# A change to a kernel

A Trainium2 kernel in raw Bass. Each change is traced through the code before it is run; then its result is given, and at the end why.

## The inputs

From the reference program:

~~~python
D_MODEL = 1024
BATCH = 1
SEQ = 256
DEPTH = 2
HEAD_DIM = 64
N_FOX = 6
N_DSA = 5
N_SB = 5
N_IDX_HEADS = 8
IDX_DIM = 64
TOPK_MAX = 256
N_MEM = 256
N_CA_HEADS = 4
CA_HEAD_DIM = 128
D_FF = 2816
ROPE_THETA = 10000.0
Q_BLOCK = 128
NORM_EPS = 1e-6
N_BRANCH = 3
HALF_STEP = 0.5
FGATE_BIAS_OFFSET = 3.0
FOX_W = N_FOX * HEAD_DIM
DSA_W = N_DSA * HEAD_DIM
SB_W = N_SB * HEAD_DIM
CA_W = N_CA_HEADS * CA_HEAD_DIM
IN_SPLITS = (3 * FOX_W, N_FOX, 3 * DSA_W, N_IDX_HEADS * IDX_DIM, IDX_DIM, N_IDX_HEADS, 3 * SB_W, N_BRANCH * D_MODEL)
D_IN = 3 * FOX_W + N_FOX + 3 * DSA_W + N_IDX_HEADS * IDX_DIM + IDX_DIM + N_IDX_HEADS + 3 * SB_W + N_BRANCH * D_MODEL
MIX_WIDTH = D_MODEL
SSD_HEADS = 8
SSD_HEAD_DIM = 64
SSD_INNER = SSD_HEADS * SSD_HEAD_DIM
SSD_GROUPS = 2
SSD_STATE = 128
SSD_CONV = 4
SSD_CHUNK = 256
SSD_XBC = SSD_INNER + 2 * SSD_GROUPS * SSD_STATE
SC_HEADS = 4
SC_HEAD_DIM = 64
SC_WIDTH = SC_HEADS * SC_HEAD_DIM
SC_CONV = 3
NSA_HEADS = 4
NSA_HEAD_DIM = 64
def setup_inputs(seed=0):
    out = dict(first_inputs(seed))
    for name, value in second_inputs(seed + 1).items():
        if name != "x":
            out[name + "_2"] = value
    return out
def setup_inputs(seed=0):
    import zlib
    import numpy as np
    out = dict(_drawn_inputs(seed))
    spreads = {}
    factors = {'ca_norm': 6.855,
     'mem_norm': 6.093,
     'ssd_d_2': 5.052,
     'ssd_norm_w_2': 3.205,
     'cmp_k_pos_2': 64.0,
     'cmp_v_pos_2': 28.475,
     'ffn_norm_w_2': 3.147,
     'ffn_conv_b_2': 3.199,
     'final_norm_w_2': 8.691,
     'ffn2_norm': 3.374}
    for name, (base, spread) in spreads.items():
        noise = np.random.default_rng([zlib.crc32(name.encode()), seed]).standard_normal(out[name].shape)
        drawn = base * np.exp(spread * noise) if base else spread * noise
        out[name] = jnp.asarray(drawn.astype(out[name].dtype))
    for name, factor in factors.items():
        out[name] = (out[name] * factor).astype(out[name].dtype)
    return out
~~~

## The kernel

This version passes the check below. Parts that the changes do not touch are left out, as marked.

~~~python
import numpy as np
import concourse.bass as bass
from concourse import mybir
import itertools
from contextlib import ExitStack
F32 = mybir.dt.float32
I32 = mybir.dt.int32
ALU = mybir.AluOpType
ACT = mybir.ActivationFunctionType
AX = mybir.AxisListType
P = 128
D = 1024
S = 256
# ... lines 14 to 17 left out
N_FOX, N_DSA, N_SB, N_IDX = 6, 5, 5, 8
FOX_W, DSA_W, SB_W = N_FOX * HD, N_DSA * HD, N_SB * HD
CA_H, CA_W = 4, 512
# ... lines 21 to 28 left out
TRI = S + P
# ... lines 30 to 39 left out
SSD_H, SSD_W = 8, 512
# ... lines 41 to 47 left out
NSA_H = 4
# ... lines 49 to 97 left out
class Banks:
    def __init__(self, n, where):
        self.n, self.where, self.queue = n, where, [(b, None) for b in range(4)]
    def count(self, entries):
        for i in range(entries):
            b, last = self.queue[i]
            if isinstance(last, str):
# ... lines 105 to 111 stand in the diff
    def take(self, kind, releaser="dve_released"):
        b, _ = self.queue.pop(0)
        self.queue.append((b, releaser))
        self.where.setdefault(kind, []).append(b)
        return b
    def widen(self):
        self.queue[:0] = [(b, None) for b in range(4, 8)]
    def narrow(self):
        self.count(len(self.queue))
# ... lines 121 to 124 left out
        self.queue = [(b, r) for b, r in self.queue if b < 4]
# ... lines 126 to 128 left out
        self.queue = [(b, None) for b, _ in self.queue]
    def released(self, name="dve_released"):
        return self.n.value(name) + sum(r == name for _, r in self.queue)
def build(nc, io, out, plan, found):
# ... lines 133 to 135 left out
    with ctx:
        ctx.enter_context(nc.allow_non_contiguous_dma(reason="a few broadcast vectors"))
        def sb(name, shape, dt=F32):
            return ctx.enter_context(nc.sbuf_tensor(name, shape, dt))
# ... lines 140 to 152 left out
        gains = sb("gains", [P, 96])
        vecs2 = sb("vecs2", [P, DEPTH, 274])
        rows1 = sb("rows1", [P, P])
# ... lines 156 to 163 left out
        bank = [ctx.enter_context(nc.psum_tensor(f"bank{i}", [P, 512], F32)) for i in range(8)]
# ... lines 165 to 167 left out
        ident = K("ident")
# ... lines 169 to 197 left out
        nsc, npT = cw(T, 2 * NSA_H, S), cw(2 * NSA_H, TRI)
# ... lines 199 to 219 left out
        mT, cbT, xdt, zE = cg(SSD_H, TRI), cg(2, TRI), cg(T, SSD_W), cg(4, S)
# ... lines 221 to 248 left out
        sem = {name: ctx.enter_context(nc.semaphore(name)) for name in (
            [f"weights_in{r}" for r in range(RING)]
            + ["ident_in", "x_in0", "x_in1", "consts_in",
               "gains_in", "rows1_in", "rows2_in", "bcast_in",
               "positions_in", "mem_in",
               "down_used",
# ... lines 255 to 289 left out
        def seen(engine, kind):
            i = seen_at.get((engine, kind), 0)
            seen_at[engine, kind] = i + 1
            return bank[where[kind][i]]
# ... lines 294 to 311 left out
        SLOTS2C = [X2[2:4], X2[4:6], X2[6:8]]
# ... lines 313 to 315 left out
        EARLY = 4
# ... lines 317 to 328 stand in the diff
            return gains[:, 16 * i + 8 * l + c:16 * i + 8 * l + c + 1]
# ... lines 330 to 333 left out
        def tile_parts(tiles):
            parts = []
            for j, (_, _, cols) in enumerate(tiles):
# ... lines 337 to 359 left out
        class Loader:
# ... lines 361 to 375 left out
            def down(self, w, l, rows, order=None):
                slots = -(-rows // (2 * P))
                tail = slots - tail_of(slots)
                for k in range(slots):
                    r = self.slot(("down_used", 1) if k < tail else ("acc_done", 4 if k == tail else 0))
                    v = ring[r][:, :].rearrange("p (c n) -> p c n", n=D)
                    first = P * order[2 * k] if order else 2 * P * k
# ... lines 383 to 390 left out
            def first(self, w_gu, between):
                r = self.slot(("up_done", 2))
                v = ring[r][:, :].rearrange("p (c n) -> p c n", n=S)
                for half, done in enumerate(("first_in", f"weights_in{r}")):
                    for a, o in ((0, 0), (P, D_FF)):
                        self.sp.dma_start(v[:, 4 * half:4 * half + 4, a:a + P],
                                          w_gu[0, 512 * half:512 * half + 512, o:o + P]
                                          .rearrange("(c p) n -> p c n", p=P)).then_inc(sem[done], 16)
                    if half == 0:
                        between()
            def ffn_s(self, w_gu, w_down, l, between=None, early=EARLY_S):
                for f in range(early - EARLY_S if between else 0, N_F):
                    self.cols(w_gu, l, [(0, f * P, P), (P, f * P + D_FF, P)],
                              ("up_done", 2) if f < early else ("product_done", 7))
                    if between and f == RING - 1:
# ... lines 406 to 412 stand in the diff
                self.down_s(w_down, l, PASS2, ALONE)
# ... lines 414 to 503 left out
        class Slots:
            def __init__(self, n):
                self.n, self.g = n, 0
            def next(self, loads):
                r = self.g % RING
                self.g += 1
                name = f"weights_in{r}"
                self.r, self.loaded = r, (name, self.n(name, 16 * loads))
                return ring[r][:, :], (sem[name], self.loaded[1])
# ... lines 513 to 517 left out
        def _(pe):
            n = Counts()
            banks = Banks(n, where)
            slots = Slots(n)
            def free(kind, releaser="dve_released"):
                last = banks.oldest()
                if last:
                    pe.wait_ge(sem[last[0]], last[1])
                return bank[banks.take(kind, releaser)]
# ... lines 527 to 544 left out
            def norm_step(tile):
                two = two_norms[0]
                sums_at, factors_at = (0.5 if late[0] else 0), (1.5 if two else 1)
                if x_turned[0]:
                    sums_at, factors_at = 1, 1.5
                if tile == sums_at:
                    if x_turned[0]:
                        pe.wait_ge(sem["x_kept"], 4)
                    pe.wait_ge(sem["sums_ready"], n("sums_ready"))
                    for src, a in ((hT, 0), (a4, T)) if two else ((hT, 0),):
# ... lines 555 to 560 stand in the diff
                        n("rstd_done", 2)
                        pe.wait_ge(sem["rstd2_done"], n("rstd2_done"))
                    else:
                        pe.wait_ge(sem["rstd_done"], n("rstd_done"))
                    for src, a in ((rstd, 0), (rstd2, S)) if two else ((rstd, 0),):
                        for t in range(T):
                            mm = pe.matmul(bank[5][:, a + t * P:a + (t + 1) * P], src[:, t:t + 1].to_broadcast([P, P]),
                                           ident, start=True, stop=True)
                    mm.then_inc(sem["rstd_spread"], 1)
                    two_norms[0] = late[0] = x_turned[0] = False
            x_turned = [True]
# ... lines 572 to 575 left out
            class Down:
# ... lines 577 to 586 left out
                def load(self, s):
                    view, loaded = slots.next(2 if self.rows(2 * s + 1) < P else 1)
                    pe.wait_ge(*loaded)
# ... lines 590 to 610 left out
            def down(src, chunks, ready, last_rows=P):
                d = Down(src, range(chunks), last_rows)
                n_slots = -(-chunks // 2)
                first = 2 * (n_slots - tail_of(n_slots))
# ... lines 615 to 618 left out
            def proj(tiles_all):
                for i, tiles in enumerate(pairs(tiles_all)):
                    view, loaded = slots.next(len(tile_parts(tiles)))
                    view = view.rearrange("p (c n) -> p c n", n=S)
                    pe.wait_ge(*loaded)
# ... lines 624 to 630 left out
                            .then_inc(sem["proj_done"], 1)
                        norm_step(k)
            def tokens(loads, width, src, kind="proj_done", releaser="dve_released"):
                view, loaded = slots.next(loads)
                view = view.rearrange("p (c n) -> p c n", n=S)
                pe.wait_ge(*loaded)
                for t in range(T):
                    b = free(kind, releaser)
                    tok(b, t, view, width, src).then_inc(sem[kind], 1)
            def gate_tiles(count):
                for _ in range(count // 2):
                    view, loaded = slots.next(1)
                    view = view.rearrange("p (c n) -> p c n", n=S)
                    pe.wait_ge(*loaded)
# ... lines 645 to 682 left out
            def first_tiles(view, loaded):
# ... lines 684 to 695 left out
                pe.wait_ge(*loaded)
# ... lines 697 to 700 left out
                        if c == 6:
                            mm.then_inc(sem["up_done"], 1)
# ... lines 703 to 709 stand in the diff
                    if f == 0 and x_turned[0]:
                        first_tiles(view, loaded)
                        continue
                    pe.wait_ge(*loaded)
                    for half in range(2):
                        b = free("up_done")
                        up(b, view, half * P, P, xg, first=(f == 0 and half == 0), tile=2 * f + half)\
# ... lines 717 to 722 stand in the diff
                    i = len(sum_slots)
                    s1, s2, s3, s4 = sums_of(i, P, 4)
                    ra, rb, rc = (bank[k][:, 0:P] for k in SETS[f % 2])
                    b11, b12, b21, b22 = hT[:, 0:4, 0:P], hT[:, 0:4, P:S], hT[:, 4:8, 0:P], hT[:, 4:8, P:S]
                    t1, t2, t3, t4 = (Th[:, k, :, :] for k in range(4))
                    pe.wait_ge(sem["sums_made"], i + 1)
                    if f > early:
                        pe.wait_ge(sem["gu_ready"], gu0 + f - 1)
# ... lines 731 to 737 stand in the diff
                        between(f)
                down_s(PASS, lambda: pe.wait_ge(sem["gu_ready"], gu0 + N_F - 1))
                banks.all_free()
# ... lines 741 to 748 stand in the diff
                        mm = pe.matmul(out_, a[:, c, :], b_[:, c, :], start=(start and c == 0), stop=(c == 3),
                                       skip_group_check=True)
                    mm.then_inc(sem["product_done"], 1)
# ... lines 752 to 757 stand in the diff
                    for half in range(2 if f < 21 else 1):
                        b = free("up_done")
                        up(b, view, half * P, P, xg, first=(p == 0 and half == 0)).then_inc(sem["up_done"], 1)
# ... lines 761 to 767 stand in the diff
                    ra, rb, rc = (bank[k][:, 0:P] for k in SETS[1 - q % 2])
                    b11, b12, b21, b22 = hT[:, 0:4, 0:P], hT[:, 0:4, P:S], hT[:, 4:8, 0:P], hT[:, 4:8, P:S]
                    t1, t2, t3, t4 = (Th[:, k, :, :] for k in range(4))
                    pe.wait_ge(sem["sums_made"], i + 1)
                    if q == 1:
                        pe.wait_ge(sem["dve_released"], banks.released())
                    if q >= 2:
                        pe.wait_ge(sem["gate_ready"], gate0 + EARLY2 + q - 1)
                        pe.wait_ge(sem["snapped"], snap0 + 5 * (q - 1))
# ... lines 777 to 781 left out
                def read(tiles):
                    pe.wait_ge(sem["gate_ready"], gate0 + len(ORDER2) - tiles)
                    pe.wait_ge(sem["snapped"], snap0 + 5 * (last_ - tiles))
                down_s(PASS2, lambda: read(1), lambda: read(0), lambda: pe.wait_ge(sem["gu_ready"], gu0 + len(ORDER2)),
# ... lines 786 to 791 left out
            def down_s(passes, first_banks, second_banks=None, all_gu=None, alone=()):
                tg0, pairs_ = n.value("tg_ready"), passes[-1][-1] + 1
                for half in range(2):
# ... lines 795 to 798 left out
                    for js in passes:
                        view, _ = slots.next(2 + 2 * len(alone) if js == passes[-1] else 2)
                        a11, a12, a21, a22 = blocks_down(slots.r, len(js))
# ... lines 802 to 807 left out
                        def product(name, where_, part, k):
                            j = js[k]
                            moving = dict(P1=guT[:, 2 * j, 0:P], P2=guT[:, 2 * j + 1, 0:P], P3=guT[:, 2 * j + 1, P:S],
                                          P4=Tg[:, j, 3, :], P5=Tg[:, j, 0, :], P6=Tg[:, j, 1, :], P7=Tg[:, j, 2, :])[name]
                            for m in range(2):
                                mm = pe.matmul(bank[4 * half + where_][:, S * part + P * m:S * part + P * (m + 1)],
                                               stat[name][:, k, P * m:P * (m + 1)], moving,
                                               start=(j == 0 and part == 0 and m == 0), stop=(j == pairs_ - 1),
                                               skip_group_check=True)
                            return mm
# ... lines 818 to 858 left out
                            last[i].then_inc(sem["attn_done"], 1)
# ... lines 860 to 877 left out
                pe.matmul(b[:, S + 8:S + 16], incl, lf[:, 1, :], start=False, stop=True).then_inc(sem["attn_done"], 1)
            def spread_row(out_, h, p0, rows_, w, start, stop):
                return pe.matmul(out_, ident[p0:p0 + rows_, p0 + h:p0 + h + 1].to_broadcast([rows_, P]),
                                 lf_sums[p0:p0 + rows_, 0:w], start=start, stop=stop, skip_group_check=True)
            def attention1():
                pe.wait_ge(sem["dve_released"], banks.released() - T)
# ... lines 884 to 896 left out
                      .then_inc(sem["attn_done"], 1)
# ... lines 898 to 905 left out
                        .then_inc(sem["attn_done"], 1)
# ... lines 907 to 926 left out
                    pe.wait_ge(sem["act_released"], kept + 2 * i + 2)
# ... lines 928 to 931 left out
                        .then_inc(sem["attn_done"], 1)
# ... lines 933 to 943 left out
                    pe.wait_ge(sem["act_released"], kept + min(2 * i + 2, N_DSA))
# ... lines 945 to 948 left out
                        .then_inc(sem["attn_done"], 1)
                outputs_kept = banks.released()
                wide = banks.narrow()
                for m in range(C):
                    if m % 2 == 0:
                        view, loaded = slots.next(10)
                        view = view.rearrange("p (m k n) -> p m k n", m=2, k=C)
                        pe.wait_ge(*loaded)
# ... lines 957 to 960 left out
                    mm.then_inc(sem["proj_done"], 1)
                    if m == 0:
                        pe.wait_ge(sem["dve_released"], outputs_kept)
# ... lines 964 to 971 left out
                          .then_inc(sem["proj_done"], 1)
# ... lines 973 to 975 left out
            def memory():
                pe.wait_ge(sem["memg_ready"], n("memg_ready"))
                for j in range(2):
                    view, loaded = slots.next(1)
                    view = view.rearrange("p (c n) -> p c n", n=S)
                    pe.wait_ge(*loaded)
                    for i in range(2):
                        b = free("proj_done")
                        up(b, view, i * P, P, memG).then_inc(sem["proj_done"], 1)
# ... lines 985 to 987 left out
                for j in range(2):
                    view, loaded = slots.next(1)
                    view = view.rearrange("p (c n) -> p c n", n=S)
                    pe.wait_ge(*loaded)
                    for i in range(2):
                        b = free("proj_done")
                        up(b, view, i * P, P, hT).then_inc(sem["proj_done"], 1)
                queries = banks.released()
                for i in range(2):
                    pe.wait_ge(sem["dve_released"], queries - 2 + 2 * i)
# ... lines 998 to 1003 left out
                        mm.then_inc(sem["attn_done"], 1)
# ... lines 1005 to 1014 left out
                kept = banks.released("act_released") - CA_H
                for h in range(CA_H):
                    pe.wait_ge(sem["act_released"], kept + h + 1)
                    b = free("attn_done")
# ... lines 1019 to 1021 left out
                    mm.then_inc(sem["attn_done"], 1)
# ... lines 1023 to 1035 stand in the diff
                            b = free(kind, releaser)
                            up(b, view, j * P, P, xg if early else hT, first=(name == "sc" and i == 0),
                               tile=i if early else None)\
                                .then_inc(sem[kind], 1)
                            if early:
                                norm_step(i)
                def pair_heads(products):
                    bs = [free("attn_done") for _ in range(2)]
# ... lines 1044 to 1047 left out
                                mm.then_inc(sem["attn_done"], 1)
# ... lines 1049 to 1060 left out
                pe.wait_ge(sem["dve_released"], banks.released() - 2)
# ... lines 1062 to 1071 left out
                for half in range(2):
                    view, loaded = slots.next(2)
                    view = view.rearrange("p (j n) -> p j n", n=P)
                    pe.wait_ge(*loaded)
# ... lines 1076 to 1084 left out
                tiles_of(SLOTS2C[0:1])
                pe.wait_ge(sem["cmp_kept"], n("cmp_kept"))
                b = free("attn_done")
                pe.matmul(b[:, 0:32], cmpG, K("fold"), start=True, stop=True).then_inc(sem["attn_done"], 1)
                decay_sums()
                tiles_of(SLOTS2C[1:2])
                pe.wait_ge(sem["operand_ready"], n("operand_ready"))
                b = free("attn_done")
# ... lines 1093 to 1102 stand in the diff
                    for h in range(NSA_H):
                        a = (t * 2 + h // 2) * 16
# ... lines 1105 to 1107 left out
                            mm.then_inc(sem["attn_done"], 1)
                tiles_of(SLOTS2Z[0:1], "gate_done", "act_released")
# ... lines 1110 to 1114 left out
                    mm.then_inc(sem["attn_done"], 1)
# ... lines 1116 to 1120 left out
                      .then_inc(sem["attn_done"], 1)
# ... lines 1122 to 1127 left out
                                   for h in (2 * i, 2 * i + 1)]).then_inc(sem["attn_done"], 1)
                out_ = Down(yT, OUT2)
# ... lines 1130 to 1141 left out
                pe.wait_ge(sem["act_released"], banks.released("act_released"))
# ... lines 1143 to 1148 left out
                        .then_inc(sem["attn_done"], 1)
# ... lines 1150 to 1155 left out
                mm.then_inc(sem["attn_done"], 1)
# ... lines 1157 to 1163 left out
                mm.then_inc(sem["attn_done"], 1)
                out_.chunk(3)
                scaled = n.value("operand_ready")
                out_.tail(4, lambda k: (sem["operand_ready"], scaled + k - 3))
                n("operand_ready", 4)
            layer = [0]
            def keep_busy(products_):
                for _ in range(products_):
                    pe.matmul(bank[7][:, 0:S], b4[:, 0, 0:P], b4[:, 0, :], start=True, stop=True)
            def x_turn(half):
                pe.wait_ge(sem[f"x_in{half}"], 16)
                for k in (2 * half, 2 * half + 1):
                    for m in (2 * k, 2 * k + 1):
                        for t in range(T):
                            mm = pe.transpose(acc(m)[:, t * P:(t + 1) * P], x_in[:, t, m * P:(m + 1) * P], ident)
# ... lines 1179 to 1181 left out
            keep_busy(5)
            pe.wait_ge(sem["ident_in"], 16)
            pe.wait_ge(sem["gains_in"], 16)
# ... lines 1185 to 1194 stand in the diff
                if l == 0:
                    pe.wait_ge(sem["consts_in"], 16)
# ... lines 1197 to 1214 left out
                mm.then_inc(sem["attn_done"], 1)
# ... lines 1216 to 1240 left out
        def _(act):
# ... lines 1242 to 1256 left out
                       .then_inc(sem["act_released"], 1)
            def exps(*parts):
                act.wait_ge(sem["exp_in"], n("exp_in"))
                for v in parts:
                    ins = act.activation(v, v, ACT.Exp)
                ins.then_inc(sem["exp_out"], 1)
            def exps_less_max(p, t, heads, w):
                act.wait_ge(sem["exp_in"], n("exp_in"))
                for h in range(heads):
                    ins = act.activation(p[:, t, h, 0:w], p[:, t, h, 0:w], ACT.Exp, bias=neg_max[:, t, h:h + 1],
                                         accum_out=exp_sum[:, t, h:h + 1])
                ins.then_inc(sem["exp_out"], 1)
            def sigmoids(*parts):
                act.wait_ge(sem["sigmoid_in"], n("sigmoid_in"))
# ... lines 1271 to 1279 left out
                        act.wait_ge(sem["proj_done"], done)
# ... lines 1281 to 1289 left out
                n("proj_done", tiles)
                for _ in range(tiles):
                    seen("act", "proj_done")
            def not_kept(banks_):
                n("attn_done", banks_)
                for _ in range(banks_):
                    seen("act", "attn_done")
# ... lines 1297 to 1309 left out
                       .then_inc(sem["act_released"], 1)
            def ffn_s(between=None, early=EARLY_S):
# ... lines 1312 to 1320 left out
                for f in range(early, N_F):
# ... lines 1322 to 1324 left out
                    for k, (product, src) in enumerate(((1, ra), (2, rc), (3, ra), (5, ra))):
                        if k == 3:
                            silu(f - 1)
                        act.wait_ge(sem["product_done"], p0 + product)
# ... lines 1329 to 1333 left out
            def ffn2_s(l):
# ... lines 1335 to 1365 left out
                for p in range(EARLY2, len(ORDER2) + 1):
# ... lines 1367 to 1370 left out
                    def snap(k, product, src):
                        if p < len(ORDER2):
                            act.wait_ge(sem["product_done"], p0 + product)
# ... lines 1374 to 1388 left out
                    if p < len(ORDER2):
                        act.wait_ge(sem["product_done"], p0 + 7)
                        act.activation(b4[:, p % 4, 0:P], ra, ACT.Copy).then_inc(sem["snapped"], 1)
# ... lines 1392 to 1444 left out
            for l in range(DEPTH):
# ... lines 1446 to 1459 left out
                exps(zS[:, :, :])
                gate_tiles(6, 6)
                for t in range(T):
# ... lines 1463 to 1469 stand in the diff
                       .then_inc(sem["act_released"], 1)
                gate_tiles(18, 2)
                for t in range(T):
                    exps_less_max(sc, t, N_DSA, P * (t + 1))
# ... lines 1474 to 1488 left out
                                       ACT.Copy).then_inc(sem["act_released"], 1)
# ... lines 1490 to 1493 left out
            for l in range(DEPTH):
# ... lines 1495 to 1501 left out
                exps(anegs[:, :])
                exps_less_max(nsc, 0, 2 * NSA_H, P)
                act.wait_ge(sem["cmp_done"], n("cmp_done", 2))
# ... lines 1505 to 1516 stand in the diff
                    b = seen("act", "gate_done")
                    act.activation(zE[:, i, :], b[:, 0:S], ACT.Silu).then_inc(sem["act_released"], 1)
                turned(npT, range(2 * NSA_H), TRI)
# ... lines 1520 to 1523 left out
                       .then_inc(sem["act_released"], 1)
# ... lines 1525 to 1527 left out
            tiles = where["attn_done"]
            act.wait_ge(sem["rstd_done"], 2 + 7 * DEPTH)
            for half in range(2):
                act.wait_ge(sem["attn_done"], len(tiles) - 2 + 2 * half)
# ... lines 1532 to 1537 left out
        def _(pool):
# ... lines 1539 to 1552 left out
            def turned_sum(j):
                b11, b12, b21, b22 = guT[:, 2 * j, 0:P], guT[:, 2 * j, P:S], guT[:, 2 * j + 1, 0:P], guT[:, 2 * j + 1, P:S]
                t1, t2, t3, t4 = (Tg[:, j, k, :] for k in range(4))
# ... lines 1556 to 1560 left out
                pool.tensor_tensor(t4, b21, t2, ALU.subtract).then_inc(sem["tg_ready"], 1)
# ... lines 1562 to 1577 left out
            def ffn2_s(l):
                gu0, snap0 = n.value("gu_ready"), n.value("snapped")
# ... lines 1580 to 1589 left out
                for p in range(EARLY2, len(ORDER2)):
                    q = p - EARLY2
                    pool.wait_ge(sem["snapped"], snap0 + 5 * q + 4)
# ... lines 1593 to 1614 left out
        def _(v):
# ... lines 1616 to 1669 left out
            def row_means():
                v.wait_ge(sem["mean_summed"], n("mean_summed"))
                ts(ms[:, :], bank[4][:, 0:T], 1.0 / D, EPS, ALU.mult, ALU.add).then_inc(sem["ms_done"], 1)
            def row_factors(between=None):
                row_means()
                if between:
                    between()
                v.wait_ge(sem["rstd_spread"], n("rstd_spread"))
                v.tensor_copy(rbc[:, :], bank[5][:, 0:S])
                v.drain()
# ... lines 1680 to 1742 left out
            def make_sums():
                i = made[0]
                made[0] += 1
                loaded, _, (r, js) = sum_slots[i]
                if i >= 3:
                    v.wait_ge(sem[sum_slots[i - 3][1][0]], sum_slots[i - 3][1][1])
                v.wait_ge(sem[loaded[0]], loaded[1])
                a11, a12, a21, a22 = blocks_up(r) if js is None else blocks_down(r, js)
                s1, s2, s3, s4 = sums_of(i, P, 4) if js is None else sums_of(i, S, js)
                tt(s1, a21, a22, ALU.add)
                tt(s3, a11, a21, ALU.subtract)
                v.drain()
                tt(s2, s1, a11, ALU.subtract)
                v.drain()
                tt(s4, a12, s2, ALU.subtract).then_inc(sem["sums_made"], 1)
            def turn_h():
                for k in range(2):
                    tt(hT[:, 4 * k:4 * k + 4, :], xg[:, 4 * k:4 * k + 4, :], spread(4), ALU.mult)
                v.drain()
                b11, b12, b21, b22 = hT[:, 0:4, 0:P], hT[:, 0:4, P:S], hT[:, 4:8, 0:P], hT[:, 4:8, P:S]
                t1, t2, t3, t4 = (Th[:, k, :, :] for k in range(4))
                tt(t1, b12, b11, ALU.subtract)
                tt(t3, b22, b12, ALU.subtract)
                v.drain()
# ... lines 1767 to 1772 stand in the diff
                    v.wait_ge(sem["up_done"], n("up_done"))
                    tt(a4[:, j, :], seen("dve", "up_done")[:, 0:S], rbc[:, :], ALU.mult)\
                        .then_inc(sem["dve_released"], 1)
                    v.drain().then_inc(sem["gate_ready"], 1)
                    v.wait_ge(sem["up_done"], n("up_done"))
                    tt(b4[:, j, :], seen("dve", "up_done")[:, 0:S], rbc[:, :], ALU.mult)\
                        .then_inc(sem["dve_released"], 1)
                def early(f):
                    j = f % 4
                    v.wait_ge(sem["gate_sigmoid"], n("gate_sigmoid"))
# ... lines 1783 to 1789 stand in the diff
                    early(0)
                    early_read(1)
                    early(1)
                    early_read(2)
                    make_sums()
# ... lines 1795 to 1806 stand in the diff
                    keep = snaps[f % 2]
# ... lines 1808 to 1813 left out
                    make_sums()
# ... lines 1815 to 1820 left out
                    tt(guT[:, f, 0:P], e4[:, j, 0:P], ra, ALU.mult).then_inc(sem["gu_ready"], 1)
# ... lines 1822 to 1825 left out
            def boundary_s(kind, gained, scale, rope=False, alone=False, last_products=None):
# ... lines 1827 to 1836 left out
                def half(p):
                    def product(where_, part):
                        return bank[4 * p + where_][:, S * part:S * (part + 1)].rearrange("p (m s) -> p m s", s=P)
# ... lines 1840 to 1866 left out
                    if alone:
                        stt(x22, product(3, 1), scale, x22, ALU.mult, ALU.add).then_inc(sem["x_ready"], 1)
# ... lines 1869 to 1900 left out
            def ffn2_s(l):
# ... lines 1902 to 1904 left out
                        .then_inc(sem["dve_released"], 1)
# ... lines 1906 to 1909 left out
                            .then_inc(sem["dve_released"], 1)
# ... lines 1911 to 1917 left out
                def product(p):
                    f = ORDER2[p]
                    w = min(P, D_FF2 - f * P)
                    v.wait_ge(sem["silu_done"], n("silu_done"))
                    if w == P:
                        v.wait_ge(sem["up_convolved"], n("up_convolved"))
                        up_ = ups[:, p % 4, :]
                    else:
                        v.wait_ge(sem["up_moved"], n("up_moved"))
                        up_ = b4[0:w, p % 4, :]
                    tt(guT[0:w, f, :], a4[0:w, p % 4, :], up_, ALU.mult).then_inc(sem["gu_ready"], 1)
# ... lines 1929 to 1938 left out
                for p in range(EARLY2, len(ORDER2)):
                    j, q = p % 4, p - EARLY2
                    _, rb, rc = (bank[k][:, 0:P] for k in SETS[1 - q % 2])
# ... lines 1942 to 1944 left out
                    v.wait_ge(sem["product_done"], p0 + 4)
# ... lines 1946 to 1953 stand in the diff
                def last_products():
                    for p in (2, 1):
                        product(len(ORDER2) - p)
# ... lines 1957 to 1960 left out
                tt(a4[0:w, 0, :], b[0:w, 0:S], rope[0:w, blk, 0, :], ALU.mult).then_inc(sem["dve_released"], 1)
# ... lines 1962 to 1969 left out
                    v.wait_ge(sem["proj_done"], n("proj_done"))
# ... lines 1971 to 1995 left out
                    v.wait_ge(sem["attn_done"], n("attn_done"))
# ... lines 1997 to 1999 left out
                    v.tensor_copy(d[p0:p1, :], b[p0:p1, 0:S]).then_inc(sem["dve_released"], 1)
# ... lines 2001 to 2008 left out
                 .then_inc(sem["dve_released"], 1)
# ... lines 2010 to 2016 left out
                ins.then_inc(sem["dve_released"], 1)
# ... lines 2018 to 2022 left out
                        v.wait_ge(sem["proj_done"], n("proj_done"))
# ... lines 2024 to 2028 left out
                        ins.then_inc(sem["dve_released"], 1)
                v.drain()
                for h in range(N_SB):
                    v.wait_ge(sem["attn_done"], n("attn_done"))
# ... lines 2033 to 2055 left out
                    v.wait_ge(sem["attn_done"], n("attn_done"))
                    tt(zS[:, h, :], seen("dve", "attn_done")[:, 0:TRI], lbS[:, h, :], ALU.add)\
                        .then_inc(sem["dve_released"], 1)
                v.drain().then_inc(sem["exp_in"], 1)
                v.wait_ge(sem["attn_done"], n("attn_done"))
# ... lines 2061 to 2067 left out
                        v.wait_ge(sem["attn_done"], n("attn_done"))
# ... lines 2069 to 2072 left out
                        ins.then_inc(sem["dve_released"], 1)
# ... lines 2074 to 2078 left out
                        v.wait_ge(sem["attn_done"], n("attn_done"))
# ... lines 2080 to 2082 left out
                            .then_inc(sem["dve_released"], 1)
# ... lines 2084 to 2115 left out
                        v.wait_ge(sem["attn_done"], n("attn_done"))
# ... lines 2117 to 2120 left out
                            .then_inc(sem["dve_released"], 1)
# ... lines 2122 to 2132 left out
                v.wait_ge(sem["act_released"], n("act_released", 24 + N_FOX + 3))
# ... lines 2134 to 2137 left out
                        v.wait_ge(sem["proj_done"], n("proj_done"))
                        tt(a4[:, k, :], gates[:, C * k + m, :], seen("dve", "proj_done")[:, 0:S], ALU.mult)\
                            .then_inc(sem["dve_released"], 1)
# ... lines 2141 to 2148 left out
                    v.wait_ge(sem["proj_done"], n("proj_done"))
                    v.tensor_copy(ckT[:, h, :], seen("dve", "proj_done")[:, 0:S]).then_inc(sem["dve_released"], 1)
                for h in range(CA_H):
                    v.wait_ge(sem["proj_done"], n("proj_done"))
# ... lines 2153 to 2155 left out
                        v.wait_ge(sem["attn_done"], n("attn_done"))
                        ts(csc[:, t, 2 * i:2 * i + 2, :], seen("dve", "attn_done")[:, :].rearrange("p (h k) -> p h k", h=2),
                           P ** -0.5, None, ALU.mult).then_inc(sem["dve_released"], 1)
# ... lines 2159 to 2169 left out
            def mixer2(l):
# ... lines 2171 to 2196 left out
                    ins.then_inc(sem["dve_released"], 1)
                def tiles_of(slots_):
                    for name, i, _ in itertools.chain(*slots_):
                        v.wait_ge(sem["proj_done"], n("proj_done"))
                        place(name, i, seen("dve", "proj_done"))
# ... lines 2202 to 2209 left out
                    v.wait_ge(sem["proj_done"], n("proj_done"))
# ... lines 2211 to 2216 left out
                v.drain().then_inc(sem["sigmoid_in"], 1)
# ... lines 2218 to 2232 left out
                            v.wait_ge(sem["attn_done"], n("attn_done"))
# ... lines 2234 to 2236 left out
                                .then_inc(sem["dve_released"], 1)
# ... lines 2238 to 2257 left out
                v.wait_ge(sem["attn_done"], n("attn_done"))
                b = seen("dve", "attn_done")
                v.tensor_copy(hid[:, :, :], b[:, 0:32].rearrange("p (i n) -> p i n", n=16)).then_inc(sem["dve_released"], 1)
# ... lines 2261 to 2266 left out
                tt(e_, e_, h_, ALU.mult).then_inc(sem["sigmoid_in"], 1)
# ... lines 2268 to 2270 left out
                tiles_of([SLOTS2C[1][0:1]])
                v.wait_ge(sem["sigmoid_out"], n("sigmoid_out", 2))
                tt(h_, h_, e_, ALU.mult).then_inc(sem["operand_ready"], 1)
                tiles_of([SLOTS2C[1][1:2]])
                v.drain().then_inc(sem["sigmoid_in"], 1)
                v.wait_ge(sem["attn_done"], n("attn_done"))
                b = seen("dve", "attn_done")
# ... lines 2278 to 2292 stand in the diff
                    for t in range(T):
# ... lines 2294 to 2304 left out
                for t in range(T):
                    v.wait_ge(sem["attn_done"], n("attn_done"))
                    tt(xdt[:, t, :].rearrange("p (h d) -> p h d", d=HD),
                       seen("dve", "attn_done")[:, :].rearrange("p (h d) -> p h d", d=HD),
                       lfn[:, t, :].unsqueeze(2).to_broadcast([P, SSD_H, HD]), ALU.mult).then_inc(sem["dve_released"], 1)
# ... lines 2310 to 2374 left out
            v.wait_ge(sem["attn_done"], n("attn_done"))
# ... lines 2376 to 2384 stand in the diff
                if l == 0:
# ... lines 2386 to 2438 left out
~~~

## The check

Each version is built for the chip and then run in the instruction-level simulator with its race detector on. The run must end, and the outputs must be finite and agree with the reference within bounds. A version can fail by a data race, a semaphore race, a deadlock, NaN or inf, wrong values, a read of memory that it has not written, or a refusal by the build. The simulator fills memory that was never written with NaN and refuses most reads of bytes that still belong to an earlier tile. The race detector takes semaphore waits and drains, with what follows from them, as order. Queue order serves between TensorE's matmuls and transposes, except in the row-tile case below; on another engine it does not order a compute instruction's write after an earlier compute instruction's read, whatever the distance. It also counts as data races, when nothing orders them, two engines on one PSUM bank and 32-partition quadrant, reads included; two matmuls from different row tiles of one tiling mode into one bank and quadrant; and two Pool instructions in which different Q7 cores both read or both write the same 16 partitions, the cores being counted from each operand's start partition. A wait on an engine's compute instruction covers its earlier compute instructions. Most reads of SBUF or PSUM bytes last written under another tensor's name are refused, padding included.

## Change 1, to the kernel above

~~~diff
--- before.py
+++ after.py
@@ -105,7 +105,7 @@
                 self.queue[i] = (b, (last, self.n(last)))
     def first(self, these):
         self.count(len(self.queue))
-        self.queue.sort(key=lambda entry: entry[0] not in these)
+        self.queue.sort(key=lambda entry: these.index(entry[0]) if entry[0] in these else len(these))
     def oldest(self):
         self.count(1)
         return self.queue[0][1]
@@ -317,12 +317,13 @@
         EARLY_S = 2
         EARLY_FIRST = 3
         N_F = D_FF // P
-        SETS = ((4, 2, 3), (5, 6, 7))
+        SETS = ((4, 3, 2), (5, 6, 7))
         PASS = ((0,), (1, 2), (3, 4), (5, 6), (7, 8), (9, 10))
         PASS2 = ((0,), (1, 2), (3, 4), (5, 6), (7, 8), (9,))
         ALONE = ((20, P), (21, D_FF2 % P))
         ORDER2 = (0, 1, 21) + tuple(range(2, 21))
         EARLY2 = 3
+        LOADS2 = (0, 1, 3, 2) + tuple(range(4, 22))
         DOWN_P = (("P1", 0, 0), ("P6", 0, 1), ("P7", 1, 0), ("P4", 1, 1), ("P5", 2, 0), ("P3", 2, 1), ("P2", 3, 0))
         def gain(name, l, c=0):
             i = ("ffn1", "mix", "ca", "mem", "ffn2").index(name)
@@ -406,7 +407,8 @@
                         between()
                 self.down_s(w_down, l, PASS)
             def ffn2_s(self, w_gu, w_down, l):
-                for p, f in enumerate(ORDER2):
+                for p in LOADS2:
+                    f = ORDER2[p]
                     w = min(P, D_FF2 - f * P)
                     self.cols(w_gu, l, [(0, f * P, w), (w, f * P + D_FF2, w)],
                               ("product_done", 7) if p >= EARLY2 else ("up_done", 2 if w == P else 1))
@@ -555,6 +557,9 @@
                         for t in range(T):
                             mm = pe.matmul(bank[4][:, a + t:a + t + 1], src[:, 0, t * P:(t + 1) * P], ones[:, 0:1],
                                            start=True, stop=True)
+                    if x_turned[0]:
+                        pe.wait_ge(sem["rows1_in"], 16 * 6)
+                        mm = pe.transpose(bank[4][:, S:S + P], rows1[:, :], ident)
                     mm.then_inc(sem["mean_summed"], 1)
                 elif tile == factors_at:
                     if two:
@@ -703,7 +708,7 @@
                 norm_step(1)
             def ffn_s(between=None, early=EARLY_S):
                 gu0 = n.value("gu_ready")
-                banks.first(SETS[0][1:])
+                banks.first((2, 3))
                 for f in range(early):
                     view, loaded = slots.next(2)
                     view = view.rearrange("p (c n) -> p c n", n=S)
@@ -717,6 +722,10 @@
                             .then_inc(sem["up_done"], 1)
                         norm_step(2 * f + half)
                 pe.wait_ge(sem["t_ready"], n("t_ready"))
+                tiles_read = banks.released()
+                def first_read(i):
+                    if i in (1, 5):
+                        pe.wait_ge(sem["dve_released"], tiles_read - 2 * EARLY_S + (1 if i == 1 else 2))
                 for f in range(early, N_F):
                     slots.next(2)
                     a11, a12, a21, a22 = blocks_up(slots.r)
@@ -731,7 +740,7 @@
                     snap0 = n.value("snapped")
                     products(((a11, b11, ra, 0, True), (s1, t1, rc, 0, True), (s2, t2, ra, 1, False),
                               (s4, b22, rc, 2, False), (s3, t3, ra, 3, False), (a12, b21, rb, 0, True),
-                              (a22, t4, ra, 4, False)), snap0)
+                              (a22, t4, ra, 4, False)), snap0, first_read if f == early == EARLY_S else None)
                     n("snapped", 4)
                     sum_slots.append((slots.loaded, ("product_done", n("product_done", 7)), (slots.r, None)))
                     if between:
@@ -741,8 +750,10 @@
                 n("gate_ready", N_F)
                 n("gu_ready", gu0 + N_F - n.value("gu_ready"))
                 chunk_order[0] = (4, 5, 0, 1, 6, 7, 2, 3)
-            def products(seven, snap0):
-                for a, b_, out_, snap, start in seven:
+            def products(seven, snap0, bank_read=None):
+                for i, (a, b_, out_, snap, start) in enumerate(seven):
+                    if bank_read:
+                        bank_read(i)
                     if snap:
                         pe.wait_ge(sem["snapped"], snap0 + snap)
                     for c in range(4):
@@ -752,6 +763,9 @@
             def ffn2_s():
                 gu0, gate0, snap0 = n.value("gu_ready"), n.value("gate_ready"), n.value("snapped")
                 for p, f in enumerate(ORDER2[:EARLY2]):
+                    if p == EARLY2 - 1:
+                        slots.next(2)
+                        first_slot = (slots.r, slots.loaded)
                     view, loaded = slots.next(2)
                     view = view.rearrange("p (c n) -> p c n", n=S)
                     pe.wait_ge(*loaded)
@@ -761,7 +775,10 @@
                         norm_step(2 * p + half)
                 pe.wait_ge(sem["t_ready"], n("t_ready"))
                 for q in range(len(ORDER2) - EARLY2):
-                    slots.next(2)
+                    if q == 0:
+                        slots.r, slots.loaded = first_slot
+                    else:
+                        slots.next(2)
                     a11, a12, a21, a22 = blocks_up(slots.r)
                     i = len(sum_slots)
                     s1, s2, s3, s4 = sums_of(i, P, 4)
@@ -1023,13 +1040,15 @@
                 weighed = banks.released() - CA_H
                 down(coT, CA_H, lambda k: (sem["dve_released"], weighed + k + 1))
             def mixer2():
-                def tiles_of(slots_, kind="proj_done", releaser="dve_released"):
+                def tiles_of(slots_, kind="proj_done", releaser="dve_released", between=None):
                     for tiles in slots_:
                         view, loaded = slots.next(len(tile_parts(tiles)))
                         view = view.rearrange("p (c n) -> p c n", n=S)
                         pe.wait_ge(*loaded)
                         for j, (name, i, _) in enumerate(tiles):
                             early = name == "sc" and i < 4
+                            if j == 1 and between:
+                                between()
                             if name == "kv":
                                 h_known()
                                 banks.widen()
@@ -1093,10 +1112,12 @@
                 pe.matmul(b[:, 0:N_CMP], w2s[:, layer[0], 0:P], hid[:, 0, 0:N_CMP], start=True, stop=True)
                 pe.matmul(b[0:N_CMP, 16:16 + HD], hid[:, 1, 0:N_CMP], w2s[:, layer[0], P:P + HD],
                           start=True, stop=True).then_inc(sem["attn_done"], 1)
-                for h in range(SSD_H):
-                    b = free("attn_done")
-                    spread_row(b[:, 0:S], h, 32 * (h % 4), 32, S, True, True).then_inc(sem["attn_done"], 1)
-                tiles_of(SLOTS2C[2:3])
+                def spread_sums(heads):
+                    for h in heads:
+                        b = free("attn_done")
+                        spread_row(b[:, 0:S], h, 32 * (h % 4), 32, S, True, True).then_inc(sem["attn_done"], 1)
+                spread_sums(range(4))
+                tiles_of(SLOTS2C[2:3], between=lambda: spread_sums(range(4, SSD_H)))
                 pe.wait_ge(sem["dve_released"], banks.released() - 2)
                 bs = [free("attn_done") for _ in range(2)]
                 for t in range(T):
@@ -1185,10 +1206,7 @@
             b = free("attn_done")
             pe.transpose(b[:, 0:16], rows1[0:16, :], ident[0:16, 0:16]).then_inc(sem["attn_done"], 1)
             x_turn(0)
-            pe.wait_ge(sem["rows1_in"], 16 * 6)
-            b = free("attn_done")
-            pe.transpose(b[:, 0:P], rows1[:, :], ident).then_inc(sem["attn_done"], 1)
-            keep_busy(3)
+            keep_busy(2)
             for l in range(DEPTH):
                 late[0] = l > 0
                 ffn_s(None if l else mem_turn, EARLY_S if l else EARLY_FIRST)
@@ -1463,7 +1481,7 @@
                     exps_less_max(sc, t, N_FOX, P * (t + 1))
                 gate_tiles(12, 6)
                 turned(pT, range(N_FOX), TRI)
-                not_kept((DSA_BANKS + CA_BANKS if l else 2) + SB_BANKS + FOX_BANKS + IDX_BANKS)
+                not_kept((DSA_BANKS + CA_BANKS if l else 1) + SB_BANKS + FOX_BANKS + IDX_BANKS)
                 for i in range(N_FOX // 2):
                     act.wait_ge(sem["attn_done"], n("attn_done"))
                     act.activation(oT[:, i, :], seen("act", "attn_done")[:, 0:S], ACT.Copy)\
@@ -1505,12 +1523,12 @@
                 act.activation(cmpG, seen("act", "cmp_tile")[:, 0:P], ACT.Copy).then_inc(sem["act_released"], 1)
                 act.drain().then_inc(sem["cmp_kept"], 1)
                 sigmoids((hidE[:, :, :], 2.0 * float(np.sqrt(2.0 / np.pi))))
-                exps(mT[:, :, :])
                 for a, b in ((0, 6), (6, 8)):
                     act.wait_ge(sem["sigmoid_in"], n("sigmoid_in"))
                     act.activation(xbc[:, a:b, :], xbc[:, a:b, :], ACT.Silu).then_inc(sem["sigmoid_out"], 1)
                     if a == 0:
-                        exps_less_max(nsc, 1, 2 * NSA_H, S)
+                        exps(mT[:, :, :])
+                exps_less_max(nsc, 1, 2 * NSA_H, S)
                 exps(cmpS[:, :, :, 0:N_CMP])
                 for i in range(4):
                     act.wait_ge(sem["gate_done"], n("gate_done"))
@@ -1767,6 +1785,8 @@
                 tt(t2, b22, t1, ALU.subtract)
                 v.drain()
                 tt(t4, b21, t2, ALU.subtract).then_inc(sem["t_ready"], 1)
+            def last_gains():
+                v.tensor_copy(gains[:, 16:96], bank[4][:, S + 16:S + 96])
             def ffn_s(between=None, early_=EARLY_S):
                 def early_read(f):
                     j = f % 4
@@ -1783,7 +1803,7 @@
                     v.drain()
                     tt(guT[:, f, :], e4[:, j, :], b4[:, j, :], ALU.mult).then_inc(sem["gu_ready"], 1)
                 if early_ > EARLY_S:
-                    row_factors()
+                    row_factors(last_gains)
                     early_read(0)
                     turn_h()
                     make_sums()
@@ -1795,12 +1815,12 @@
                     early(2)
                 else:
                     row_factors(make_sums)
+                    turn_h()
                     early_read(0)
-                    turn_h()
+                    early_read(1)
+                    make_sums()
                     early(0)
-                    early_read(1)
                     early(1)
-                    make_sums()
                 for f in range(early_, N_F):
                     j = f % 4
                     ra, rb, rc = (bank[k][:, 0:P] for k in SETS[f % 2])
@@ -1946,8 +1966,12 @@
                     tt(a4[:, j, P:S], keep[:, 2, :], rc, ALU.add)
                     v.wait_ge(sem["product_done"], p0 + 6)
                     tt(a4[:, j, 0:P], keep[:, 0, :], rb, ALU.add).then_inc(sem["gate_ready"], 1)
-                    product(p - 2)
-                    make_sums()
+                    if p < len(ORDER2) - 1:
+                        product(p - 2)
+                        make_sums()
+                    else:
+                        make_sums()
+                        product(p - 2)
                     conv(p)
                     n("product_done", 7)
                     n("snapped", 5)
@@ -2278,15 +2302,17 @@
                 v.tensor_copy(kcT[:, 0:N_CMP], b[:, 0:N_CMP])
                 v.tensor_copy(vcs[0:N_CMP, :], b[0:N_CMP, 16:16 + HD]).then_inc(sem["dve_released"], 1)
                 for h in range(SSD_H):
+                    if h == 4:
+                        tiles_of([SLOTS2C[2][0:1]])
                     v.wait_ge(sem["attn_done"], n("attn_done"))
                     b = seen("dve", "attn_done")
                     stt(mT[:, h, 0:S], b[:, 0:S], cq[:, 0, h:h + 1], K("causal_t", 0, S), ALU.subtract, ALU.add)
                     stt(mT[:, h, S:TRI], b[:, P:S], cq[:, 1, h:h + 1], K("causal_t", S, TRI), ALU.subtract, ALU.add)\
                         .then_inc(sem["dve_released"], 1)
                 v.drain().then_inc(sem["exp_in"], 1)
+                tiles_of([SLOTS2C[2][1:2]])
+                v.drain().then_inc(sem["sigmoid_in"], 1)
                 less_max(nsc[:, 1, :, :], 1, 8, S)
-                tiles_of(SLOTS2C[2:3])
-                v.drain().then_inc(sem["sigmoid_in"], 1)
                 for g in sharing(NSA_H):
                     v.wait_ge(sem["attn_done"], n("attn_done"))
                     b = seen("dve", "attn_done")[:, 0:NSA_H * 16].rearrange("p (t h n) -> p t h n", t=T, h=2)
@@ -2376,9 +2402,6 @@
             v.tensor_copy(gains[:, 0:16], seen("dve", "attn_done")[:, 0:16]).then_inc(sem["dve_released"], 1)
             v.drain()
             boundary("turned", lambda c: gain("ffn1", 0, c))
-            v.wait_ge(sem["attn_done"], n("attn_done"))
-            v.tensor_copy(gains[:, 16:96], seen("dve", "attn_done")[:, 16:96]).then_inc(sem["dve_released"], 1)
-            v.drain()
             for l in range(DEPTH):
                 ffn_s(None if l else mem_work, EARLY_S if l else EARLY_FIRST)
                 boundary_s("add", lambda c: gain("mix", l, c), 0.5, rope=(l == 0))
~~~

### Trace

1. The hunks, in order.
- `Banks.first`: sorts by position in `these`.
- Constants: `SETS[0]` becomes (4,3,2); `LOADS2` is added.
- Loader `ffn2_s`: position 3 loads before position 2.
- `norm_step`: the `rows1` transpose goes to bank 4, columns 256..383, before `mean_summed`.
- PE `ffn_s`/`products`: `first((2, 3))`, and `dve_released` waits before products 1 and 5.
- PE `ffn2_s`: slot for q=0 taken before the narrow slot.
- PE `mixer2`: spreads 4..7 go between the two tiles of `SLOTS2C[2]`.
- PE prologue: one wait, one `free("attn_done")` and one transpose go; `keep_busy` 3 to 2.
- ACT: `not_kept` 2 to 1 for l=0; exps and silus reordered.
- DVE: `last_gains`; early order in the `else` branch; last `ffn2_s` trip; `mixer2` order; old gains copy removed.

2. Bank order. `first` calls `self.count(len(self.queue))` before sorting, so every entry carries its release count. At layer 0 the queue after one take is [1,2,3,0] and sorts to [2,3,1,0]. Three early f take 2,3,1,0,2,3. f=3 uses `SETS[1]` (5,6,7). f=4 uses 4,3,2 and waits `gu_ready` at gu0+3, which is after f=2's tiles in banks 2 and 3 were read. This closes.

3. Layer 1, early=2. Tiles go to 2,3,x,y. `tiles_read = banks.released()` counts pending strings, so it is the total R after all four releases. DVE now runs `turn_h()` before `early_read(0)`, so `t_ready` no longer covers banks 2 and 3. Is each guarded? Product 0 writes ra, bank 4, whose last read (`ts(ms...)`) precedes `t_ready`. Product 1 writes rc = bank 2 and waits R-4+1, the gate tile of f=0, which sat in bank 2. Product 5 writes rb = bank 3 and waits R-4+2, its up tile in bank 3. Exact pairing, and it depends on the new `SETS`. Product 3 reuses rc after that wait. Banks 0 and 1 are in no set. f=3 touches 5,6,7; bank 5's `rbc` copy precedes `t_ready`.

4. Deadlock there? PE has issued all four early tiles before waiting `t_ready`. DVE needs only `up_done` for both `early_read`s. ACT needs `gate_ready` twice, both given before `early(0)` waits `gate_sigmoid`. The second `make_sums` needs the f=3 load and an older product, neither depending on `early`. No cycle. Read after write: b4 of f=0 is drained by the drain inside `early_read(1)`, and b4 of f=1 by the drains in `make_sums`. `early(0)` and `early(1)` therefore read landed values.

5. `rows1`. In layer 0 `x_turned` gives sums_at 1; `x_kept` at 4 is waited first, so the turned x has left bank 4. The means use columns 0.. of bank 4 and the transpose 256..383: disjoint. No later matmul accumulates on them, so the cleared bits do no harm. `mean_summed` now sits on the transpose, and the Trainium skill (TensorE page) says matmuls complete in program order, so it covers the sums too. DVE reads `bank[4][:, S + 16:S + 96]` after `v.wait_ge(sem["mean_summed"]...)`. The source shape [P,80] matches gains 16:96. The operands are fp32 PSUM to SBUF on VectorE, which is legal. Bank 4's next writer is f=4, behind `t_ready`.

6. Who reads gains 16..95 first? The norms "mix", "ca", "mem", "ffn2" start at column 16; the first printed use is `boundary_s`, after the `v.drain()` that ends the `rbc` copy. Boundary "turned" uses ffn1, columns 0..15, drained as before. The removed drain also stood between the boundary and the norm; `row_factors` drains before `turn_h` reads `xg`. `rows1_in` is waited later than before, so it cannot add a cycle; `ident_in` is already waited.

7. Counts after the removal. PE drops one `attn_done` take, DVE drops one wait, and ACT skips 1 instead of 2 at l=0. One prologue bank remains, so 1 is right. The final ACT wait uses `len(tiles)`, which shrinks as well. `keep_busy(2)` still writes bank 7 only.

8. `LOADS2`. Loads run p=0,1,3,2,4. PE takes slots 0,1, then `slots.next(2)` for p=3 at `p == EARLY2 - 1`, then the narrow one; q=0 restores `slots.r, slots.loaded`, and q=1 calls `next` for p=4. The order matches. Do the release totals shift? `up_done` increments run 2,2,1 and `product_done` 7,7,...: each semaphore keeps its own order. p=3's weights are read after `sums_made`, whose DVE maker waits `loaded`. The narrow load waits only on an older slot, so nothing is circular.

9. `ffn2_s` last trip, p=21: `make_sums()` then `product(19)`. Does the sum need something `product(19)` frees? Its load waits on earlier `product_done`; PE's q=18 asks for `gate_ready` of p=20 and `snapped`, not `gu_ready`. It closes. `conv(21)` reads a4[:,1], drained within `make_sums`; `product(19)` uses slot 3. The body of `conv` is left out.

10. `mixer2`. PE: spreads 0..3, tile 0, spreads 4..7, tile 1. DVE: at h=4 `tiles_of([SLOTS2C[2][0:1]])`, then 4..7, then `[1:2]`. Releases match the takes one for one. `banks.released() - 2` formerly left out the two tiles; now it leaves out spread 7 and tile 1. What must it cover? The compressed scores need `kcT`, copied before spread 0, so spread 6's release covers it.

11. ACT there. DVE `exp_in`: mT, nsc, cmpS; ACT: mT, nsc, cmpS. `sigmoid_in`: hidE, xbc 0:6, xbc 6:8, in the same order on both. DVE signals sigmoid for 6:8 before `less_max`, and ACT takes silu 6:8 before the nsc exps, so neither blocks. Two weakenings: `sigmoid_out` for 0:6 no longer implies mT is exponentiated, and `sigmoid_out` for 6:8 no longer implies nsc is exponentiated. The consumers are left out; `exp_out` keeps its order for them.

12. Weighing. No fault is found. The riskiest new access is product 1 writing bank 2 before DVE may have read the f=0 gate tile; it is closed by `pe.wait_ge(sem["dve_released"], tiles_read - 2 * EARLY_S + (1 if i == 1 else 2))`. The remaining doubt is a hidden consumer relying on the old ACT order, or a hidden WAR in `conv`. The forecast is a pass.

Verdict before the run: it passes the check (chance of passing: 80 in 100).

### Result

The version passed the check. It also gave the right result on a Trainium2 chip.

## Why change 1 passed

A near version failed with a data race:

~~~text
PsumBankConflict: PSUM bank conflict (core 0): Activation READ(bank2) and the earlier DVE READ(bank2) both use PSUM bank 2, partitions 0-31, and nothing orders them: the earlier instruction is DVE instruction #465 and engine Activation is only synchronized with DVE instructions through #428.
[cut]
~~~

From that version to this one:

~~~diff
--- before.py
+++ after.py
@@ -1482,5 +1482,5 @@
                 gate_tiles(12, 6)
                 turned(pT, range(N_FOX), TRI)
-                not_kept((DSA_BANKS + CA_BANKS if l else 2) + SB_BANKS + FOX_BANKS + IDX_BANKS)
+                not_kept((DSA_BANKS + CA_BANKS if l else 1) + SB_BANKS + FOX_BANKS + IDX_BANKS)
                 for i in range(N_FOX // 2):
                     act.wait_ge(sem["attn_done"], n("attn_done"))
~~~

The easiest place to break is the bookkeeping of a removed bank. The prologue loses `b = free("attn_done")` with its `rows1` transpose, and DVE loses the matching wait and `seen("dve", "attn_done")`. The transpose now writes `bank[4][:, S:S + P]` and is signalled by `mean_summed`.

ACT finds its banks by position: `not_kept` advances both `n("attn_done", banks_)` and the `seen` index. One `attn_done` take remains before layer 0, so ACT must skip `1`. That literal keeps the next `seen("act", "attn_done")` on the first of the three FoX outputs.

The near version differs only in keeping `2`. Every FoX read then moves one entry on, and the third lands on an entry that DVE also consumes. The message reports an Activation read and a DVE read of bank 2, partitions 0-31, with nothing ordering them; the mis-indexed copy is the likely pair, since the message does not name the code line. The deciding rule comes from the check and the PSUM skill page: two engines in one bank and quadrant conflict, reads included.

The other new order is also explicit. Layer 1 products 1 and 5 overwrite banks 2 and 3 only after `first_read` waits for `tiles_read - 2 * EARLY_S` plus 1 and plus 2. A version without those waits was not run.

The trace in hindsight. The forecast was right. Step 7 decided the place where the near version broke: one take gone on PE, one wait gone on DVE, and "1 is right" for ACT. Step 3 closed the early bank reuse with the correct counts.

Step 8 is sound. Step 9 is false in "PE's q=18 asks for `gate_ready` of p=20": the wait is gate0 + 3 + 18 - 1 = gate0 + 20, which is positions 0 to 19, so p=19. Its conclusion stands.

Steps 9 and 11 leaned on left-out lines (`conv`, the `sigmoid_out` consumers). The pass settles those doubts for this check, and the correct chip result agrees.

To carry over. When a change removes or moves a PSUM bank whose readers find it by position, recount every engine's skip constant as well as the producer's take and the consumer's wait.
